# A change to a kernel

A Trainium2 kernel in Tile for eight cores. Each change is traced through the code before it is run; then its result is given, and at the end why.

## The inputs

From the reference program:

~~~python
D_MODEL = 2048
BATCH = 1
SEQ = 512
DEPTH = 1
PLE_DIM = 256
ATTN_WIDTH = D_MODEL // 2
CONV_WIDTH = D_MODEL - ATTN_WIDTH
HEAD_DIM = 64
N_Q_HEADS = ATTN_WIDTH // HEAD_DIM
N_KV_HEADS = 4
GQA_GROUP = N_Q_HEADS // N_KV_HEADS
KV_WIDTH = N_KV_HEADS * HEAD_DIM
WINDOW = 128
BLOCK = 128
ROT_DIM = HEAD_DIM // 4
ROPE_THETA = 500000.0
CONV_K = 3
CONV_GROUPS = 16
EPS = 1e-6
NEG_INF = -1e30
SEG_WIDTHS = (ATTN_WIDTH, KV_WIDTH, KV_WIDTH, ATTN_WIDTH,
              CONV_WIDTH, CONV_WIDTH, CONV_WIDTH, CONV_WIDTH)
IN_WIDTH = sum(SEG_WIDTHS)
SPLITS = [int(v) for v in np.cumsum(SEG_WIDTHS)[:-1]]
kernel_name = "hymba_swa_sink_shortconv_ple"
_drawn_inputs = setup_float32
def setup_float32(seed: int = 0) -> dict:
    key = jax.random.key(0)
    ks = jax.random.split(key, 16)
    f32 = jnp.float32
    nrm = lambda k, shape, scale: jax.random.normal(k, shape, f32) * scale
    return {
        "x": nrm(ks[0], (BATCH, SEQ, D_MODEL), 1.0),
        "p": nrm(ks[1], (DEPTH, BATCH, SEQ, PLE_DIM), 1.0),
        "norm_gain": 1.0 + nrm(ks[2], (DEPTH, D_MODEL), 0.02),
        "w_in": nrm(ks[3], (DEPTH, D_MODEL, IN_WIDTH), D_MODEL ** -0.5),
        "q_norm_gain": 1.0 + nrm(ks[4], (DEPTH, HEAD_DIM), 0.02),
        "k_norm_gain": 1.0 + nrm(ks[5], (DEPTH, HEAD_DIM), 0.02),
        "attn_sinks": nrm(ks[6], (DEPTH, N_Q_HEADS), 0.5),
        "conv_w": nrm(ks[7], (DEPTH, CONV_K, CONV_WIDTH), CONV_K ** -0.5),
        "w_out": nrm(ks[8], (DEPTH, D_MODEL, D_MODEL), D_MODEL ** -0.5),
        "ple_gate_norm_gain": 1.0 + nrm(ks[9], (DEPTH, D_MODEL), 0.02),
        "w_ple_gate": nrm(ks[10], (DEPTH, D_MODEL, D_MODEL), D_MODEL ** -0.5),
        "b_ple_gate": nrm(ks[11], (DEPTH, D_MODEL), 0.01),
        "w_ple_proj": nrm(ks[12], (DEPTH, PLE_DIM, D_MODEL), PLE_DIM ** -0.5),
        "ple_norm_gain": 1.0 + nrm(ks[13], (DEPTH, D_MODEL), 0.02),
    }
def setup_float32(seed=0):
    import zlib
    import numpy as np
    out = dict(_drawn_inputs(seed))
    spreads = {}
    factors = {'norm_gain': 3.79,
     'q_norm_gain': 180.33,
     'k_norm_gain': 154.707,
     'attn_sinks': 200.0,
     'ple_gate_norm_gain': 200.0,
     'b_ple_gate': 200.0,
     'ple_norm_gain': 200.0}
    for name, (base, spread) in spreads.items():
        noise = np.random.default_rng([zlib.crc32(name.encode()), seed]).standard_normal(out[name].shape)
        drawn = base * np.exp(spread * noise) if base else spread * noise
        out[name] = __import__('jax').numpy.asarray(drawn.astype(out[name].dtype))
    for name, factor in factors.items():
        out[name] = (out[name] * factor).astype(out[name].dtype)
    return out
def setup_inputs():
    return {k: jnp.asarray(v).astype(jnp.bfloat16) for k, v in setup_float32(0).items()}
~~~

## The kernel

This version passes the check below.

~~~python
import numpy as np
import ml_dtypes
import concourse.bass as bass
from concourse import mybir
BF = mybir.dt.bfloat16
F16 = mybir.dt.float16
F32 = mybir.dt.float32
AF = mybir.ActivationFunctionType
OP = mybir.AluOpType
ET = mybir.EngineType
AX = mybir.AxisListType
EPS = 1e-6
NEG = -1e30
GROUPS = [list(range(8))]
def input_shard_spec():
    return {}
def _tables():
    half = 8
    inv = np.power(np.float32(500000.0), -np.arange(half, dtype=np.float32) * np.float32(2.0) / np.float32(16.0))
    ang = np.arange(512, dtype=np.float32)[:, None] * inv.astype(np.float32)[None, :]
    c, s = np.cos(ang), np.sin(ang)
    rope = np.concatenate([c, c, -s, s], axis=1).astype(np.float32)
    rope = rope.reshape(4, 128, 32)
    rope = np.stack([rope[[0, 0, 1]], rope[[1, 2, 3]]]).transpose(0, 2, 1, 3)
    q = np.arange(128)[:, None]
    k = np.arange(128)[None, :]
    cur = np.where(k <= q, 0.0, NEG)
    m0 = np.concatenate([np.full((128, 128), NEG), cur], axis=1)
    m1 = np.concatenate([np.where(k > q, 0.0, NEG), cur], axis=1)
    mask = np.stack([m0, m1]).astype(np.float32)
    flag = np.stack([np.zeros((128, 1)), np.ones((128, 1))]).astype(np.float32)
    return np.ascontiguousarray(rope).reshape(256, 3, 32), mask.reshape(256, 256), flag.reshape(256, 1)
def kernel(tc, ins, outs):
    nc = tc.nc
    out = outs[0][0]
    x = ins["x"][0]
    p_in = ins["p"][0, 0]
    w_in = ins["w_in"][0]
    w_out = ins["w_out"][0]
    w_gate = ins["w_ple_gate"][0]
    w_proj = ins["w_ple_proj"][0]
    rope_np, mask_np, flag_np = _tables()
    rope_d = nc.inline_tensor(rope_np, name="rope_tab")
    mask_d = nc.inline_tensor(mask_np, name="mask_tab")
    flag_d = nc.inline_tensor(flag_np, name="flag_tab")
    id16_d = nc.inline_tensor(np.eye(128, dtype=np.float16), name="id16_tab")
    idbf_d = nc.inline_tensor(np.eye(128).astype(ml_dtypes.bfloat16), name="idbf_tab")
    id32_d = nc.inline_tensor(np.eye(128, dtype=np.float32), name="id32_tab")
    with (
        tc.sbuf_pool(name="cst", bufs=1) as cp,
        tc.sbuf_pool(name="big", bufs=1) as bp,
        tc.sbuf_pool(name="wrk", bufs=2) as wp,
        tc.psum_pool(name="psA", bufs=4) as pA,
        tc.psum_pool(name="psB", bufs=2) as pB,
        tc.psum_pool(name="psT", bufs=2) as pT,
    ):
        id16 = cp.tile([128, 128], F16, name="id16")
        idbf = cp.tile([128, 128], BF, name="idbf")
        id32 = cp.tile([128, 128], F32, name="id32")
        gn16 = cp.tile([16, 128], BF, name="gn16")
        rope = cp.tile([128, 3, 32], F32, name="rope")
        mask = cp.tile([128, 2, 256], F32, name="mask")
        flag = cp.tile([128, 1], F32, name="flag")
        qg = cp.tile([128, 64], BF, name="qg")
        kg = cp.tile([128, 64], BF, name="kg")
        sink = cp.tile([128, 4], BF, name="sink")
        convw = cp.tile([128, 2, 3], BF, name="convw")
        pgg = cp.tile([128, 2], BF, name="pgg")
        bgate = cp.tile([128, 256], BF, name="bgate")
        eg = cp.tile([128, 256], BF, name="eg")
        xc = [bp.tile([128, 2048], BF, name=f"xc{b}") for b in range(3)]
        wq = [bp.tile([128, 8, 256], BF, name=f"wq{i}") for i in range(2)]
        wkv = bp.tile([128, 16, 128], BF, name="wkv")
        wz = [bp.tile([128, 16, 256], BF, name=f"wz{i}") for i in range(5)]
        wpj = bp.tile([128, 2, 256], BF, name="wpj")
        pt = bp.tile([128, 4, 256], BF, name="pt")
        xs = bp.tile([128, 4, 256], BF, name="xs")
        mixa = [bp.tile([128, 2, 128], BF, name=f"mixa{n}") for n in range(2)]
        mixA = [bp.tile([128, 8, 2, 128], BF, name=f"mixA{n}") for n in range(2)]
        mixc = [bp.tile([128, 2, 128], BF, name=f"mixc{n}") for n in range(2)]
        mixC = [bp.tile([128, 8, 2, 128], BF, name=f"mixC{n}") for n in range(2)]
        x2g = [bp.tile([128, 2, 128], BF, name=f"x2g{c}") for c in range(4)]
        x2G = [bp.tile([128, 8, 2, 128], BF, name=f"x2G{c}") for c in range(4)]
        stat = bp.tile([128, 8], F32, name="stat")
        statA = bp.tile([128, 8, 8], F32, name="statA")
        ob = [bp.tile([128, 256], BF, name=f"ob{c}") for c in range(4)]
        oall = [bp.tile([128, 8, 256], BF, name=f"oall{c}") for c in range(4)]
        hT = bp.tile([128, 16, 384], F16, name="hT")
        w_v = w_in.rearrange("(a p) c -> p a c", p=128)
        with (
            tc.collective(
                replica_groups=GROUPS,
                shared_outs=[t[:] for t in (*mixA, *mixC, *x2G, statA, *oall)],
                sems=13,
            ) as cc,
            tc.manual_schedule(engines={ET.PE, ET.SP, ET.Pool}),
        ):
            sems = iter(cc.sems)
            def allgather(dst, src, pattern):
                s = next(sems)
                inc = cc.remote_dma_broadcast_einops(dst, src, remote_sem=s, repeat=pattern)
                cc.wait_inc(s, inc, acquire=[dst])
            def ag_fm(dst, src):
                allgather(dst[:].rearrange("p r s f -> p r (s f)"), src[:].rearrange("p s f -> p (s f)"), "R p f -> S p R f")
            def after(dma, inst, why):
                tc.add_manual_dep(
                    dma.ins, inst.ins.name,
                    mybir.DependencyInfo(mybir.DependencyClass.Sync, mybir.DependencyReason.DATA),
                    reason=why,
                )
            nc.scalar.dma_start(out=idbf[:], in_=idbf_d[:, :])
            nc.scalar.dma_start(out=gn16[:], in_=ins["norm_gain"][0].rearrange("(j p) -> j p", p=128))
            nc.scalar.dma_start(out=id16[:], in_=id16_d[:, :])
            pid = nc.sync.partition_id()
            grp = pid // 2
            half = pid % 2
            nc.sync.dma_start(out=xc[1][:], in_=x[bass.ds(half * 256, 128), :])
            def ld_w(dst, lo, hi, col, width):
                return nc.sync.dma_start(out=dst, in_=w_v[:, lo:hi, bass.ds(col, width)])
            ld_w(wq[0][:], 0, 8, grp * 256, 256)
            nc.sync.dma_start(out=xc[2][:], in_=x[bass.ds(half * 256 + 128, 128), :])
            ld_w(wq[1][:], 8, 16, grp * 256, 256)
            nc.sync.dma_start(out=xc[0][:], in_=x[bass.ds(half * 128, 128), :])
            ld_w(wkv[:, :, 0:64], 0, 16, 1024 + grp * 64, 64)
            ld_w(wkv[:, :, 64:128], 0, 16, 1280 + grp * 64, 64)
            nc.sync.dma_start(out=rope[:], in_=rope_d[bass.ds(half * 128, 128), :, :])
            nc.sync.dma_start(out=qg[:], in_=ins["q_norm_gain"][0:1, :].to_broadcast([128, 64]))
            nc.sync.dma_start(out=kg[:], in_=ins["k_norm_gain"][0:1, :].to_broadcast([128, 64]))
            nc.sync.dma_start(out=sink[:], in_=ins["attn_sinks"][0:1, bass.ds(grp * 4, 4)].to_broadcast([128, 4]))
            cbase = [2560 + 1024, 2560 + 2048, 1536, 2560 + 3072, 2560]
            def ld_z(i):
                for k in range(2):
                    ld_w(wz[i][:, k * 8:k * 8 + 8, :], k * 8, k * 8 + 8, cbase[i] + grp * 256, 256)
            ld_z(0)
            nc.sync.dma_start(out=mask[:, 0, :], in_=mask_d[bass.ds(half * 128, 128), :])
            nc.sync.dma_start(out=mask[:, 1, :], in_=mask_d[128:256, :])
            nc.sync.dma_start(out=flag[:], in_=flag_d[bass.ds(half * 128, 128), :])
            ld_z(1)
            with nc.allow_non_contiguous_dma("tiny per-partition vectors"):
                for s in range(2):
                    nc.sync.dma_start(
                        out=convw[:, s, :],
                        in_=ins["conv_w"][0][:, bass.ds(grp * 256 + s * 128, 128)].rearrange("k c -> c k"),
                    )
                nc.sync.dma_start(
                    out=pgg[:], in_=ins["ple_gate_norm_gain"][0][bass.ds(pid * 256, 256)].rearrange("(s p) -> p s", s=2)
                )
            ld_z(2)
            ld_z(3)
            ld_z(4)
            nc.sync.dma_start(out=xs[:], in_=x[:, bass.ds(pid * 256, 256)].rearrange("(c p) d -> p c d", p=128))
            nc.sync.dma_start(out=pt[:], in_=p_in.rearrange("(a p) d -> p a d", p=128))
            nc.sync.dma_start(out=wpj[:], in_=w_proj[:, bass.ds(pid * 256, 256)].rearrange("(a p) d -> p a d", p=128))
            wo_v = w_out[:, bass.ds(pid * 256, 256)].rearrange("(a p) c -> p a c", p=128)
            wo = [bp.tile([128, 2048], BF, name=f"xc{i + 1}")[:].rearrange("p (a c) -> p a c", a=8) for i in range(2)]
            for k in range(2):
                nc.sync.dma_start(out=wo[k], in_=wo_v[:, k * 8:k * 8 + 8, :])
            nc.sync.dma_start(out=id32[:], in_=id32_d[:, :])
            nc.sync.dma_start(out=bgate[:], in_=ins["b_ple_gate"][0:1, bass.ds(pid * 256, 256)].to_broadcast([128, 256]))
            nc.sync.dma_start(out=eg[:], in_=ins["ple_norm_gain"][0:1, bass.ds(pid * 256, 256)].to_broadcast([128, 256]))
            warm = cp.tile([128, 512], BF, name="warm")
            nc.gpsimd.memset(warm[:], 0.0)
            act0 = cp.tile([128, 1], F32, name="act0")
            nc.scalar.activation(act0[:], warm[:, 0:1], AF.Tanh)
            nhalf = cp.tile([128, 8], F32, name="nhalf")
            nc.gpsimd.memset(nhalf[:], -0.5)
            def rsqrt(dst, ss, scale, n, eps=EPS):
                t = wp.tile([128, 8], F32, name="rsq_t")
                nc.vector.tensor_scalar(t[:, :n], ss, scale, eps, OP.mult, OP.add)
                nc.gpsimd.tensor_tensor(dst, t[:, :n], nhalf[:, :n], OP.pow)
            for i in range(12):
                wps = pA.tile([128, 512], F32, name="a")
                nc.tensor.matmul(wps[:], lhsT=warm[:, 0:128], rhs=warm[:], start=True, stop=True)
            gps = pT.tile([128, 16], BF, name="tp")
            nc.tensor.transpose(gps[:], gn16[:], idbf[0:16, 0:16])
            gnT = cp.tile([128, 16], F32, name="gnT")
            nc.vector.tensor_copy(gnT[:], gps[:])
            def h_block(b):
                h16 = wp.tile([128, 2048], F16, name="h16")
                ss = wp.tile([128, 2], F32, name="ss")
                nc.scalar.activation(h16[:, 0:1024], xc[b][:, 0:1024], AF.Square, accum_out=ss[:, 0:1])
                nc.vector.tensor_tensor_reduce(
                    h16[:, 1024:2048], xc[b][:, 1024:2048], xc[b][:, 1024:2048], 1.0, 0.0, OP.mult, OP.add, ss[:, 1:2]
                )
                st = wp.tile([128, 1], F32, name="st")
                nc.vector.tensor_tensor(st[:], ss[:, 0:1], ss[:, 1:2], OP.add)
                rinv = wp.tile([128, 1], F32, name="rinv")
                rsqrt(rinv[:], st[:], 1.0 / 2048.0, 1)
                for k in range(2):
                    nc.vector.tensor_scalar(
                        h16[:, k * 1024:k * 1024 + 1024], xc[b][:, k * 1024:k * 1024 + 1024], rinv[:], None, OP.mult
                    )
                for k in range(2):
                    tph = pT.tile([128, 8, 128], F16, name="tp")
                    for a in range(8):
                        nc.tensor.transpose(tph[:, a, :], h16[:, (k * 8 + a) * 128:(k * 8 + a + 1) * 128], id16[:])
                    bs = slice(b * 128, (b + 1) * 128)
                    if k == 0:
                        nc.vector.tensor_tensor(
                            hT[:, 0:8, bs], tph[:], gnT[:, 0:8].unsqueeze(2).to_broadcast([128, 8, 128]), OP.mult
                        )
                    else:
                        for a in range(8):
                            nc.scalar.activation(hT[:, 8 + a, bs], tph[:, a, :], AF.Copy, scale=gnT[:, 8 + a:9 + a])
            def tok_proj(z, b, w, n):
                for a in range(16):
                    nc.tensor.matmul(z, lhsT=hT[:, a, b * 128:(b + 1) * 128], rhs=w(a), start=(a == 0), stop=(a == 15))
            def wqa(a):
                return wq[a // 8][:, a % 8, :]
            qf = bp.tile([128, 2, 4, 64], F32, name="qf")
            kf = bp.tile([128, 3, 1, 64], F32, name="kf")
            v16 = bp.tile([128, 3, 64], F16, name="v16")
            def q_block(n):
                zq = pA.tile([128, 256], F32, name="a")
                tok_proj(zq[:], n + 1, wqa, 256)
                nc.scalar.copy(qf[:, n].rearrange("p h d -> p (h d)"), zq[:])
            def kv_block(b):
                zk = pA.tile([128, 128], F32, name="a")
                tok_proj(zk[:], b, lambda a: wkv[:, a, :], 128)
                nc.scalar.copy(kf[:, b, 0, :], zk[:, 0:64])
                nc.scalar.copy(v16[:, b, :], zk[:, 64:128])
            h_block(1)
            q_block(0)
            h_block(2)
            q_block(1)
            h_block(0)
            kv_block(1)
            kv_block(2)
            kv_block(0)
            sinkf = cp.tile([128, 4], F32, name="sinkf")
            nc.vector.tensor_copy(sinkf[:], sink[:])
            def norm_rope(src, gain, C, n, r0, post, dst):
                m = C * n
                sq = wp.tile([128, C, n, 64], F32, name=f"nr_sq{n}", bufs=1)
                nc.vector.tensor_tensor(sq[:], src, src, OP.mult)
                sv = wp.tile([128, 8], F32, name="nr_ss")
                nc.vector.tensor_reduce(sv[:, 0:m].rearrange("p (c h) -> p c h", h=n), sq[:], AX.X, OP.add)
                rv = wp.tile([128, 8], F32, name="nr_r")
                rsqrt(rv[:, 0:m], sv[:, 0:m], post / 64.0, m, post * EPS)
                nrm = wp.tile([128, m, 64], F32, name=f"nr_n{n}", bufs=1)
                nc.vector.tensor_tensor(
                    nrm[:], src.rearrange("p c h d -> p (c h) d"), rv[:, 0:m].unsqueeze(2).to_broadcast([128, m, 64]), OP.mult
                )
                nc.vector.tensor_tensor(nrm[:], nrm[:], gain[:].unsqueeze(1).to_broadcast([128, m, 64]), OP.mult)
                nv = nrm[:].rearrange("p (c h) d -> p c h d", h=n)
                nc.scalar.copy(dst[:, :, :, 16:64], nv[:, :, :, 16:64])
                t1 = wp.tile([128, C, n, 16], F32, name=f"nr_t1{n}")
                t2 = wp.tile([128, C, n, 16], F32, name=f"nr_t2{n}")
                rc = rope[:, r0:r0 + C, 0:16].unsqueeze(2).to_broadcast([128, C, n, 16])
                r1 = rope[:, r0:r0 + C, 16:24].unsqueeze(2).to_broadcast([128, C, n, 8])
                r2 = rope[:, r0:r0 + C, 24:32].unsqueeze(2).to_broadcast([128, C, n, 8])
                nc.vector.tensor_tensor(t1[:], nv[:, :, :, 0:16], rc, OP.mult)
                nc.vector.tensor_tensor(t2[:, :, :, 0:8], nv[:, :, :, 8:16], r1, OP.mult)
                nc.vector.tensor_tensor(t2[:, :, :, 8:16], nv[:, :, :, 0:8], r2, OP.mult)
                nc.vector.tensor_tensor(dst[:, :, :, 0:16], t1[:], t2[:], OP.add)
            q16 = bp.tile([128, 2, 4, 64], F16, name="q16")
            k16 = bp.tile([128, 3, 2, 64], F16, name="k16")
            norm_rope(qf[:], qg, 2, 4, 1, 64.0, q16[:])
            norm_rope(kf[:], kg, 3, 1, 0, 1.0, k16[:, :, 0:1, :])
            nc.scalar.copy(k16[:, :, 1, :], k16[:, :, 0, :])
            def proj(i, s, lo, hi, z):
                for a in range(16):
                    nc.tensor.matmul(
                        z, lhsT=wz[i][:, a, s * 128:(s + 1) * 128], rhs=hT[:, a, lo:hi], start=(a == 0), stop=(a == 15)
                    )
            ccs = bp.tile([128, 2, 258], F32, name="ccs")
            u = bp.tile([128, 2, 258], F32, name="u")
            for s in range(2):
                z = pB.tile([128, 258], F32, name="mm")
                proj(0, s, 126, 384, z[:])
                nc.scalar.copy(ccs[:, s, :], z[:])
            qT = bp.tile([128, 2, 2, 128], F16, name="qT")
            tq = pT.tile([128, 8, 128], F16, name="tp")
            for n in range(2):
                for hp in range(2):
                    nc.tensor.transpose(
                        tq[:, n * 2 + hp, :], q16[:, n, 2 * hp:2 * hp + 2, :].rearrange("p h d -> p (h d)"), id16[:]
                    )
            nc.scalar.copy(qT[:].rearrange("p n h t -> p (n h) t"), tq[:, 0:4, :])
            kT = bp.tile([128, 3, 128], F16, name="kT")
            tk = pT.tile([128, 8, 128], F16, name="tp")
            for b in range(3):
                nc.tensor.transpose(tk[:, b, :], k16[:, b].rearrange("p h d -> p (h d)"), id16[:])
            nc.vector.tensor_copy(kT[:], tk[:, 0:3, :])
            def u_part(s):
                z = pB.tile([128, 258], F32, name="mm")
                proj(1, s, 126, 384, z[:])
                nc.vector.tensor_tensor(u[:, s, :], z[:], ccs[:, s, :], OP.mult)
            u_part(0)
            scs = {}
            for n in range(2):
                for hh in range(2):
                    scs[n, hh] = pA.tile([128, 2, 256], F32, name="a")
                for hp in range(2):
                    for hh in range(2):
                        hs = slice(hh * 64, (hh + 1) * 64)
                        nc.tensor.matmul(
                            scs[n, hh][:, hp, :], lhsT=qT[hs, n, hp, :],
                            rhs=kT[hs, n:n + 2, :].rearrange("p b t -> p (b t)"), start=True, stop=True,
                        )
            def softmax(n):
                ep = wp.tile([128, 2048], F16, name="h16")[:].rearrange("p (i h k) -> p i h k", i=2, h=4)
                e, pr = ep[:, 0], ep[:, 1]
                mx = wp.tile([128, 4], F32, name="mx")
                nm = wp.tile([128, 4], F32, name="nm")
                sm4 = wp.tile([128, 4, 256], F32, name="sm4", bufs=1)
                se = wp.tile([128, 4], F32, name="se")
                sk = wp.tile([128, 4], F32, name="sk")
                for h in range(4):
                    nc.vector.tensor_tensor_reduce(
                        sm4[:, h, :], scs[n, h % 2][:, h // 2, :], mask[:, n, :], 1.0, sinkf[:, h:h + 1],
                        OP.add, OP.max, mx[:, h:h + 1],
                    )
                nc.vector.tensor_scalar(nm[:], mx[:], -1.0, None, OP.mult)
                nc.vector.tensor_tensor(sk[:], sinkf[:], mx[:], OP.subtract)
                for h in range(4):
                    nc.scalar.activation(e[:, h, :], sm4[:, h, :], AF.Exp, bias=nm[:, h:h + 1], accum_out=se[:, h:h + 1])
                nc.scalar.activation(sk[:], sk[:], AF.Exp)
                nc.vector.tensor_tensor(se[:], se[:], sk[:], OP.add)
                nc.vector.reciprocal(se[:], se[:])
                for h in range(4):
                    nc.vector.tensor_scalar(pr[:, h, :], e[:, h, :], se[:, h:h + 1], None, OP.mult)
                return pr
            prs = [softmax(n) for n in range(2)]
            u_part(1)
            nc.vector.tensor_scalar(u[:, :, 0:2], u[:, :, 0:2], flag[:], None, OP.mult)
            cv = bp.tile([128, 2, 256], F32, name="cv")
            for s in range(2):
                nc.vector.tensor_scalar(cv[:, s, :], u[:, s, 2:258], convw[:, s, 2:3], None, OP.mult)
                nc.vector.scalar_tensor_tensor(cv[:, s, :], u[:, s, 1:257], convw[:, s, 1:2], cv[:, s, :], OP.mult, OP.add)
                nc.vector.scalar_tensor_tensor(cv[:, s, :], u[:, s, 0:256], convw[:, s, 0:1], cv[:, s, :], OP.mult, OP.add)
            def silu2(z, dst):
                t = wp.tile([128, 256], F32, name="silu_t")
                nc.scalar.activation(t[:], z[:], AF.Tanh, scale=0.5)
                nc.vector.scalar_tensor_tensor(dst, t[:], 1.0, z[:], OP.add, OP.mult)
            sga = bp.tile([128, 2, 256], F32, name="sga")
            sgc = bp.tile([128, 2, 256], F32, name="sgc")
            def gate_proj(i, s, dst):
                z = pB.tile([128, 256], F32, name="mm")
                proj(i, s, 128, 384, z[:])
                silu2(z, dst[:, s, :])
            gate_proj(2, 0, sga)
            gate_proj(2, 1, sga)
            def pt_blocks(n, pr):
                tp = pT.tile([128, 2, 2, 2, 128], F16, name="tp")
                for h in range(4):
                    for b in range(2):
                        nc.tensor.transpose(tp[:, b, h % 2, h // 2, :], pr[:, h, b * 128:(b + 1) * 128], id16[:])
                pTs = wp.tile([128, 2, 2, 256], F16, name="pTs")
                nc.scalar.copy(pTs[:].rearrange("p b h t -> p (b h t)"), tp[:].rearrange("p b h k t -> p (b h k t)"))
                return pTs
            def pv(n, pTs):
                av = pA.tile([128, 2, 128], F32, name="a")
                for hh in range(2):
                    hs = slice(hh * 64, (hh + 1) * 64)
                    for b in range(2):
                        nc.tensor.matmul(
                            av[hs, :, :].rearrange("p k t -> p (k t)"), lhsT=v16[:, n + b, :], rhs=pTs[:, b, hh, :],
                            start=(b == 0), stop=(b == 1),
                        )
                nc.vector.scalar_tensor_tensor(
                    mixa[n][:], av[:], 0.5, sga[:, :, n * 128:(n + 1) * 128], OP.mult, OP.mult
                )
                ag_fm(mixA[n], mixa[n])
            pts0 = pt_blocks(0, prs[0])
            gate_proj(3, 0, sgc)
            pv(0, pts0)
            pts1 = pt_blocks(1, prs[1])
            gate_proj(3, 1, sgc)
            pv(1, pts1)
            nc.vector.scalar_tensor_tensor(sgc[:], sgc[:], 0.5, cv[:], OP.mult, OP.mult)
            for n in range(2):
                zcb = pB.tile([128, 2, 128], F32, name="mm")
                for s in range(2):
                    proj(4, s, (n + 1) * 128, (n + 2) * 128, zcb[:, s, :])
                nc.vector.tensor_tensor(mixc[n][:], zcb[:], sgc[:, :, n * 128:(n + 1) * 128], OP.mult)
                ag_fm(mixC[n], mixc[n])
            pT_all = bp.tile([128, 2, 512], BF, name="pT_all")
            tpp = pT.tile([128, 8, 128], BF, name="tp")
            for c in range(4):
                for a in range(2):
                    nc.tensor.transpose(tpp[:, a * 4 + c, :], pt[:, c, a * 128:(a + 1) * 128], idbf[:])
            nc.scalar.copy(pT_all[:].rearrange("p a t -> p (a t)"), tpp[:].rearrange("p a t -> p (a t)"))
            e_sb = bp.tile([128, 4, 256], F32, name="e_sb")
            for c in range(4):
                ze = pB.tile([128, 256], F32, name="mm")
                for a in range(2):
                    nc.tensor.matmul(
                        ze[:], lhsT=pT_all[:, a, c * 128:(c + 1) * 128], rhs=wpj[:, a, :], start=(a == 0), stop=(a == 1)
                    )
                ej = wp.tile([128, 256], F32, name="ej")
                nc.scalar.activation(ej[:], ze[:], AF.Square, accum_out=stat[:, c:c + 1])
                nc.scalar.copy(e_sb[:, c, :], ze[:])
            ORDER = (0, 2, 1, 3)
            x2t = bp.tile([128, 4, 256], F32, name="x2t")
            z2s = {}
            for c in ORDER:
                z2s[c] = pA.tile([128, 2, 128], F32, name="a")
                for s in range(2):
                    nc.tensor.matmul(
                        z2s[c][:, s, :], lhsT=xs[:, c, s * 128:(s + 1) * 128], rhs=idbf[:],
                        start=(s == 0), stop=False, skip_group_check=True,
                    )
            def out_part(c, k, mixX):
                for s in range(2):
                    for a in range(8):
                        m = nc.tensor.matmul(
                            z2s[c][:, s, :], lhsT=wo[k][:, a, s * 128:(s + 1) * 128],
                            rhs=mixX[c % 2][:, 2 * (a // 2) + c // 2, a % 2, :],
                            start=False, stop=(k == 1 and a == 7), skip_group_check=True,
                        )
                return m
            for c in ORDER:
                m = out_part(c, 0, mixA)
            wg_v = w_gate[:, bass.ds(pid * 256, 256)].rearrange("(a p) c -> p a c", p=128)
            wg = [bp.tile([128, 8, 256], BF, name=f"wq{i}") for i in range(2)]
            for k in range(2):
                d = nc.sync.dma_start(out=wg[k][:], in_=wg_v[:, k * 8:k * 8 + 8, :])
                if k == 0:
                    after(d, m, "the gate weights queue behind the mix exchange")
            x2fs = {}
            for c in ORDER:
                out_part(c, 1, mixC)
                z2 = z2s[c]
                for s in range(2):
                    nc.vector.tensor_scalar(x2g[c][:, s, :], z2[:, s, :], pgg[:, s:s + 1], None, OP.mult)
                x2f = wp.tile([128, 2, 128], F32, name="x2f", bufs=4)
                nc.scalar.copy(x2f[:], z2[:])
                x2fs[c] = x2f
                ag_fm(x2G[c], x2g[c])
            for c in ORDER:
                zt = pB.tile([128, 256], F32, name="mm")
                for s in range(2):
                    nc.tensor.transpose(zt[:, s * 128:(s + 1) * 128], x2fs[c][:, s, :], id32[:])
                ej = wp.tile([128, 256], F32, name="ej")
                nc.scalar.activation(ej[:], zt[:], AF.Square, accum_out=stat[:, 4 + c:5 + c])
                nc.vector.tensor_copy(x2t[:, c, :], zt[:])
            allgather(statA[:], stat[:], "R p f -> S p R f")
            ssum = cp.tile([128, 8], F32, name="ssum")
            nc.vector.tensor_reduce(ssum[:], statA[:].rearrange("p r f -> p f r"), AX.X, OP.add)
            rst = cp.tile([128, 8], F32, name="rst")
            rsqrt(rst[:], ssum[:], 1.0 / 2048.0, 8)
            for c in ORDER:
                eh = e_sb[:, c, :]
                nc.vector.tensor_scalar(eh, eh, rst[:, c:c + 1], 0.5, OP.mult, OP.mult)
                nc.vector.tensor_tensor(eh, eh, eg[:], OP.mult)
                nc.vector.tensor_tensor(x2t[:, c, :], eh, x2t[:, c, :], OP.add)
            for c in ORDER:
                zg = pA.tile([128, 256], F32, name="a")
                for a in range(16):
                    nc.tensor.matmul(
                        zg[:], lhsT=x2G[c][:, a // 2, a % 2, :], rhs=wg[a // 8][:, a % 8, :], start=(a == 0), stop=(a == 15)
                    )
                gt = wp.tile([128, 256], F32, name="gt")
                nc.vector.scalar_tensor_tensor(gt[:], zg[:], rst[:, 4 + c:5 + c], bgate[:], OP.mult, OP.add)
                nc.scalar.activation(gt[:], gt[:], AF.Tanh, scale=0.5)
                nc.vector.tensor_tensor(gt[:], gt[:], e_sb[:, c, :], OP.mult)
                nc.vector.tensor_tensor(ob[c][:], gt[:], x2t[:, c, :], OP.add)
                allgather(oall[c][:], ob[c][:], "R p f -> S p R f")
                nc.sync.dma_start(
                    out=out[c * 128:(c + 1) * 128, :],
                    in_=oall[c][:].rearrange("p r f -> p (r f)"),
                )
~~~

## The check

Each version is built for the chip and then run in the instruction-level simulator with its race detector on. The run must end, and the outputs must be finite and agree with the reference within bounds. A version can fail by a data race, a semaphore race, a deadlock, NaN or inf, wrong values, a read of memory that it has not written, or a refusal by the build. The simulator fills memory that was never written with NaN and refuses most reads of bytes that still belong to an earlier tile. Tile gives a tile its slot at its first write; tiles of one tag take their slots in the order in which the code first writes them, while other ready work may be reordered; a deadlock over slots is found when the kernel is built. The race detector takes semaphore waits and drains, with what follows from them, as order. Queue order serves between TensorE's matmuls and transposes, except in the row-tile case below; on another engine it does not order a compute instruction's write after an earlier compute instruction's read, whatever the distance. It also counts as data races, when nothing orders them, two engines on one PSUM bank and 32-partition quadrant, reads included; two matmuls from different row tiles of one tiling mode into one bank and quadrant; and two Pool instructions in which different Q7 cores both read or both write the same 16 partitions, the cores being counted from each operand's start partition. A wait on an engine's compute instruction covers its earlier compute instructions. Most reads of SBUF or PSUM bytes last written under another tensor's name are refused, padding included.

## Change 1, to the kernel above

~~~diff
--- before.py
+++ after.py
@@ -2,6 +2,7 @@
 import ml_dtypes
 import concourse.bass as bass
 from concourse import mybir
+from concourse.replica_groups import CoreAddress, get_dma_mask_from_physical, logical_to_physical_core_id
 BF = mybir.dt.bfloat16
 F16 = mybir.dt.float16
 F32 = mybir.dt.float32
@@ -100,6 +101,22 @@
                 s = next(sems)
                 inc = cc.remote_dma_broadcast_einops(dst, src, remote_sem=s, repeat=pattern)
                 cc.wait_inc(s, inc, acquire=[dst])
+            def gather0(dst, src, rows):
+                sem = next(sems)
+                for arm in tc.SwitchCoreId([ET.Pool, ET.SP]):
+                    me = arm.logical % 8
+                    base = arm.logical - me
+                    def phys(r):
+                        return logical_to_physical_core_id(base + r, arm.node_id_4)
+                    to = CoreAddress.from_physical(phys(0))
+                    cc.remote_dma(
+                        dst[:, me, :], src[:], remote_sem=sem, pid=to.pnc, routing_id=to.rid,
+                        dma_engine_mask=get_dma_mask_from_physical(phys(me), phys(0)),
+                    )
+                    if me == 0:
+                        total = sum(get_dma_mask_from_physical(phys(r), phys(0)).bit_count() for r in range(8))
+                        cc.wait_inc(sem, total, acquire=[dst[:]])
+                        nc.sync.dma_start(out=rows, in_=dst[:].rearrange("p r f -> p (r f)"))
             def ag_fm(dst, src):
                 allgather(dst[:].rearrange("p r s f -> p r (s f)"), src[:].rearrange("p s f -> p (s f)"), "R p f -> S p R f")
             def after(dma, inst, why):
@@ -415,9 +432,7 @@
             wg_v = w_gate[:, bass.ds(pid * 256, 256)].rearrange("(a p) c -> p a c", p=128)
             wg = [bp.tile([128, 8, 256], BF, name=f"wq{i}") for i in range(2)]
             for k in range(2):
-                d = nc.sync.dma_start(out=wg[k][:], in_=wg_v[:, k * 8:k * 8 + 8, :])
-                if k == 0:
-                    after(d, m, "the gate weights queue behind the mix exchange")
+                nc.sync.dma_start(out=wg[k][:], in_=wg_v[:, k * 8:k * 8 + 8, :])
             x2fs = {}
             for c in ORDER:
                 out_part(c, 1, mixC)
@@ -456,8 +471,4 @@
                 nc.scalar.activation(gt[:], gt[:], AF.Tanh, scale=0.5)
                 nc.vector.tensor_tensor(gt[:], gt[:], e_sb[:, c, :], OP.mult)
                 nc.vector.tensor_tensor(ob[c][:], gt[:], x2t[:, c, :], OP.add)
-                allgather(oall[c][:], ob[c][:], "R p f -> S p R f")
-                nc.sync.dma_start(
-                    out=out[c * 128:(c + 1) * 128, :],
-                    in_=oall[c][:].rearrange("p r f -> p (r f)"),
-                )
+                gather0(oall[c], ob[c], out[c * 128:(c + 1) * 128, :])
~~~

### Trace

1. Hunks in order.
 - Import: adds `CoreAddress`, `get_dma_mask_from_physical` and `logical_to_physical_core_id`.
 - `gather0`: takes one of `cc.sems`, opens a per-core switch on Pool and SP, sends `src` into `dst[:, me, :]` on group core 0, and places a wait and an output DMA in the arm where `me == 0`.
 - Gate weights: the manual edge from `m`, the last `out_part(c, 0, mixA)` matmul, to the `wg[0]` load is removed. Tags `wq0` and `wq1` are touched.
 - Tail: the four all-gathers of `oall[c]` and four output DMAs per core become four `gather0` calls.

2. Semaphore supply. Uses of `next(sems)`: `mixA` 2, `mixC` 2, `x2G` 4, `statA` 1, `gather0` 4, which makes 13. `sems=13` matches. `next(sems)` stands outside the arm loop, so all arms of one call share a semaphore and no call takes eight. Each semaphore serves one exchange, so increments of c=0 cannot satisfy the wait of c=2.

3. Shapes. `oall[c]` is [128, 8, 256] BF, so `dst[:, me, :]` is [128, 256]; `ob[c]` is [128, 256] BF. For me=0 the bytes per partition are 0..511, for me=3 they are 1536..2047, for me=7 they are 3584..4095. The eight writes are disjoint and together fill all 4096 bytes. The output view `p (r f)` is [128, 2048], equal to `out[c*128:(c+1)*128, :]`. Core r holds columns r*256 onward because `xs`, `wg`, `bgate` and `eg` use `pid * 256`, so slot r lands in the right columns.

4. Is the count right? Core r sends with the mask for phys(r) to phys(0). Core 0 waits for the sum over r=0..7 of the bit counts of those same masks, its own send included. The Trainium skill states that each participating engine's last descriptor is a strongly ordered +1 on the semaphore, landing after that engine's data, and that only the full count means all data landed. If a remote send adds one per masked engine, the wait is met exactly when all eight slots are full. The skill also describes the HWDGE sequencer filling in the remaining 16 − k, and SWDGE posting 16; whether `remote_dma` with an explicit mask does either is not shown. The formula names masks per sender, which agrees with one increment per selected engine. More increments than the sum counts would let the wait pass early; the printed lines do not show any.

5. Can core 0 read `oall[c]` too early? The output DMA reads `dst` after `cc.wait_inc(sem, total, acquire=[dst[:]])` in the same arm. Acquire makes the wait the producer of `dst`, and Tile then orders the SP DMA behind it. The DMA is on SP and the switch lists both Pool and SP, so both run that arm. No read precedes the wait.

6. Can a remote write reach core 0 before its `oall` slot is ready? The four tiles are still in `shared_outs`, have unique names with `bufs=1`, and have no other writer or reader. No later tile takes those bytes. On cores 1 to 7 `oall` is not locally written or read, so unfilled bytes there are harmless.

7. Does the send wait for `ob[c]`? `ob[c]` is written by the VectorE add just before; `src[:]` is a tracked tile read inside each arm, so the switch depends on that add. `ob[c]` is a separate tile for each c and is not rewritten, so an unfinished send cannot meet an overwrite.

8. Can the arms hang? Calls run in c order 0, 2, 1, 3. On core 0, Pool or SP may block on c=0 until seven peers send. Peers have no `cc.wait_inc` in their arms, and their sends stand outside `if me == 0`. The later work for c=2 uses PE, VectorE and ScalarE; its last Pool operation, `rsqrt(rst[:], ...)`, is before all of these calls. So core 0's wait holds up nothing that a peer needs, and peers need nothing further from core 0 after `x2G` and `statA`. No cycle appears.

9. Routing. For arm.logical 0..7, base is 0 and `phys(0)` is logical core 0 mapped to physical. Core 0's own arm sends to itself by its own address. Whether the library allows a self-addressed send is not in the printed lines; the sender's term r=0 is counted in `total`, which fits its being a real send.

10. Removed edge. `wg[0]` takes the slot of `wq0`, last read by `q_block` matmuls; `wg[1]` takes that of `wq1`. Those releases are tracked by Tile independently of the manual dependency, whose reason text speaks only of queueing. Without it the loads start earlier, after the `q_block` readers; on SP they come after `wo`, whose slots `xc1`/`xc2` are released by `h_block(1)` and `h_block(2)`. None of those waits on a later SP instruction. The reads of `wg` in the final loop follow the loads under the same tile objects. This closes.

11. Removed tail. Cores 1 to 7 no longer write `out` at all. Is that output examined on every core? Each core formerly wrote the full tensor. If each core's copy is compared, seven would remain unwritten and give NaN. The deciding line, which core's output is read, is not printed. The code explicitly assembles all rows on group core 0, where `out` is complete: four calls of 128 rows cover 512 rows by 2048 columns.

12. Weighing. No certain fault was found in memory, order, counts or slots. The riskiest new access is core 0's output DMA from `oall[c]`, closed by `cc.wait_inc(sem, total, acquire=[dst[:]])`. The remaining doubts are the unwritten output on cores 1 to 7 and the builder's handling of masked and self-addressed sends; neither is decided by a printed line. The forecast is a pass.

Verdict before the run: it passes the check (chance of passing: 66 in 100).

### Result

The version passed the check.

## Why change 1 passed

A near version read memory that it had not written, or went out of bounds:

~~~text
concourse.bass_interp.WorkerFailure: Worker process crashed during simulation: 2 (exit code 1), 3 (exit code 1), 4 (exit code 1), 5 (exit code 1), 6 (exit code 1), 7 (exit code 1), 8 (exit code 1)
Worker 2 raised RuntimeError: Attempt to read data for sbuf tensor oall0_162 (id: 56) accessed memory that's uninitialized
(The other workers' errors are in this exception's `raised`, and on stderr.)
~~~

From that version to this one:

~~~diff
--- before.py
+++ after.py
@@ -102,7 +102,7 @@
                 inc = cc.remote_dma_broadcast_einops(dst, src, remote_sem=s, repeat=pattern)
                 cc.wait_inc(s, inc, acquire=[dst])
-            def gather0(dst, src):
+            def gather0(dst, src, rows):
                 sem = next(sems)
-                for arm in tc.SwitchCoreId([ET.Pool]):
+                for arm in tc.SwitchCoreId([ET.Pool, ET.SP]):
                     me = arm.logical % 8
                     base = arm.logical - me
@@ -117,4 +117,5 @@
                         total = sum(get_dma_mask_from_physical(phys(r), phys(0)).bit_count() for r in range(8))
                         cc.wait_inc(sem, total, acquire=[dst[:]])
+                        nc.sync.dma_start(out=rows, in_=dst[:].rearrange("p r f -> p (r f)"))
             def ag_fm(dst, src):
                 allgather(dst[:].rearrange("p r s f -> p r (s f)"), src[:].rearrange("p s f -> p (s f)"), "R p f -> S p R f")
@@ -471,7 +472,3 @@
                 nc.vector.tensor_tensor(gt[:], gt[:], e_sb[:, c, :], OP.mult)
                 nc.vector.tensor_tensor(ob[c][:], gt[:], x2t[:, c, :], OP.add)
-                gather0(oall[c], ob[c])
-                nc.sync.dma_start(
-                    out=out[c * 128:(c + 1) * 128, :],
-                    in_=oall[c][:].rearrange("p r f -> p (r f)"),
-                )
+                gather0(oall[c], ob[c], out[c * 128:(c + 1) * 128, :])
~~~

The riskiest access is the read of `oall[c]` by the output DMA, because only group core 0 ever receives data there. Every core sends into `dst[:, me, :]` at `CoreAddress.from_physical(phys(0))`, so on cores 1 to 7 nothing writes `oall[c]`.

The line that keeps it right is `nc.sync.dma_start(out=rows, ...)` inside `if me == 0`. Only core 0's arm reads the tile.

The near version had that DMA after the call, outside the arms, so all eight cores ran it. After the join, a dependent waits for the largest count over the arms, and the join pads the arms that announced less. On cores 1 to 7 the wait was therefore met with no data, and the DMA read bytes never written. The message fits: workers 2 to 8 crashed, seven in all, and worker 2 names `oall0_162`. That workers count from 1, so that worker 1 is core 0, is likely rather than printed.

On core 0 the read is ordered by `cc.wait_inc(sem, total, acquire=[dst[:]])`, which makes this later read of `dst` wait for all eight senders' increments. The deciding rules are the simulator's refusal of unwritten reads, from the message, and the count rules of the collective. No chip was run.

The trace in hindsight. The forecast was right. Steps 5 and 6 decided it: the only read of `oall[c]` is in core 0's arm behind the acquire, and on cores 1 to 7 the tile is "not locally written or read".

Step 8 is false for Pool in "Pool or SP may block on c=0 until seven peers send": as called here, `cc.wait_inc` executes nothing and holds no engine. On SP the output DMA does wait for the count, which also includes core 0's own send, and the end of the kernel waits for it too. Its finding of no cycle stands.

The result settles, for the simulator, the doubts of steps 4, 9 and 11: the mask count, the self-addressed send, and the `out` that cores 1 to 7 never write. Steps 4, 9 and 11 left these to lines not printed.

To carry over. When an all-gather becomes a gather to one core, check that every later read of the destination also runs only on that core, since after the join the other cores are not held by a count that stands for data they never receive.
